# A change to a kernel

A Trainium2 kernel in Tile. Each change is traced through the code before it is run; then its result is given, and at the end why.

## The inputs

From the reference program:

~~~python
D_MODEL = 1024
BATCH = 1
SEQ = 256
DEPTH = 2
N_EVEN = (DEPTH + 1) // 2
N_ODD = DEPTH // 2
POOL_WINDOWS = (2, 4, 8, 16)
POOL_GROUPS = len(POOL_WINDOWS)
POOL_GROUP_DIM = D_MODEL // POOL_GROUPS
SSM_EXPAND = 2
SSM_D_INNER = SSM_EXPAND * D_MODEL
SSM_HEAD_DIM = 64
SSM_N_HEADS = SSM_D_INNER // SSM_HEAD_DIM
SSM_N_GROUPS = 8
SSM_HEADS_PER_GROUP = SSM_N_HEADS // SSM_N_GROUPS
SSM_D_STATE = 128
SSM_CONV = 4
SSM_CHUNK = 128
SSM_BC_DIM = SSM_N_GROUPS * SSM_D_STATE
SSM_CONV_DIM = SSM_D_INNER + 2 * SSM_BC_DIM
SSM_IN_DIM = SSM_D_INNER + SSM_CONV_DIM + SSM_N_HEADS
D_FF_DENSE = 2816
N_EXPERTS = 8
TOP_K = 2
D_FF_EXPERT = 3584
NORM_EPS = 1e-6
SSM_NORM_EPS = 1e-5
DT_MIN = 1e-3
DT_MAX = 1e-1
kernel_name = "hybrid_pool_ssd_moe_trunk"
_drawn_inputs = setup_inputs
def setup_inputs(seed: int = 0) -> dict:
    key = jax.random.key(seed)
    ks = jax.random.split(key, 32)
    f32 = jnp.float32
    def nrm(k, shape, fan_in):
        return jax.random.normal(k, shape, f32) * (fan_in ** -0.5)
    def gain(k, shape):
        return 1.0 + 0.1 * jax.random.normal(k, shape, f32)
    dt0 = jnp.exp(jax.random.uniform(ks[14], (N_ODD, SSM_N_HEADS), f32)
                  * (np.log(DT_MAX) - np.log(DT_MIN)) + np.log(DT_MIN))
    dt_bias = dt0 + jnp.log(-jnp.expm1(-dt0))
    return {
        "x": jax.random.normal(ks[0], (BATCH, SEQ, D_MODEL), f32),
        "pool_norm_w": gain(ks[1], (N_EVEN, D_MODEL)),
        "pool_w": nrm(ks[2], (N_EVEN, POOL_GROUPS, POOL_GROUP_DIM, POOL_GROUP_DIM), POOL_GROUP_DIM),
        "pool_scale": 0.5 + 0.05 * jax.random.normal(ks[3], (N_EVEN, D_MODEL), f32),
        "dense_norm_w": gain(ks[4], (N_EVEN, D_MODEL)),
        "dense_w_gate": nrm(ks[5], (N_EVEN, D_MODEL, D_FF_DENSE), D_MODEL),
        "dense_w_up": nrm(ks[6], (N_EVEN, D_MODEL, D_FF_DENSE), D_MODEL),
        "dense_w_down": nrm(ks[7], (N_EVEN, D_FF_DENSE, D_MODEL), D_FF_DENSE),
        "ssd_norm_w": gain(ks[8], (N_ODD, D_MODEL)),
        "ssd_w_in": nrm(ks[9], (N_ODD, D_MODEL, SSM_IN_DIM), D_MODEL),
        "ssd_conv_w": 0.5 * jax.random.normal(ks[10], (N_ODD, SSM_CONV, SSM_CONV_DIM), f32),
        "ssd_conv_b": 0.02 * jax.random.normal(ks[11], (N_ODD, SSM_CONV_DIM), f32),
        "ssd_dt_bias": dt_bias,
        "ssd_a_log": jnp.log(jax.random.uniform(ks[12], (N_ODD, SSM_N_HEADS), f32, 1.0, 16.0)),
        "ssd_d": gain(ks[13], (N_ODD, SSM_N_HEADS)),
        "ssd_gate_norm_w": gain(ks[15], (N_ODD, SSM_D_INNER)),
        "ssd_w_out": nrm(ks[16], (N_ODD, SSM_D_INNER, D_MODEL), SSM_D_INNER),
        "moe_norm_w": gain(ks[17], (N_ODD, D_MODEL)),
        "moe_w_router": nrm(ks[18], (N_ODD, D_MODEL, N_EXPERTS), D_MODEL),
        "moe_w_gate": nrm(ks[19], (N_ODD, N_EXPERTS, D_MODEL, D_FF_EXPERT), D_MODEL),
        "moe_w_up": nrm(ks[20], (N_ODD, N_EXPERTS, D_MODEL, D_FF_EXPERT), D_MODEL),
        "moe_w_down": nrm(ks[21], (N_ODD, N_EXPERTS, D_FF_EXPERT, D_MODEL), D_FF_EXPERT),
        "final_norm_w": gain(ks[22], (D_MODEL,)),
    }
def setup_inputs(seed=0):
    import zlib
    import numpy as np
    out = dict(_drawn_inputs(seed))
    spreads = {}
    factors = {}
    for name, (base, spread) in spreads.items():
        noise = np.random.default_rng([zlib.crc32(name.encode()), seed]).standard_normal(out[name].shape)
        drawn = base * np.exp(spread * noise) if base else spread * noise
        out[name] = __import__('jax').numpy.asarray(drawn.astype(out[name].dtype))
    for name, factor in factors.items():
        out[name] = (out[name] * factor).astype(out[name].dtype)
    return out
~~~

## The kernel

This version passes the check below. Parts that the changes do not touch are left out, as marked.

~~~python
from contextlib import ExitStack
import concourse.bass as bass
import concourse.tile as tile
from concourse import mybir
from concourse._compat import with_exitstack
F32 = mybir.dt.float32
F32R = mybir.dt.float32r
BF16 = mybir.dt.bfloat16
I32 = mybir.dt.int32
AF = mybir.ActivationFunctionType
ALU = mybir.AluOpType
AX = mybir.AxisListType
P = 128
D = 1024
T = 256
WINDOWS = (2, 4, 8, 16)
NFD = 11
NPAIR = 4
NE = 8
NFB = 7
NEG = -1e30
C_PN, C_GN, C_CB, C_CW, C_DTB, C_AL, C_MN, C_RT = 0, 8, 24, 56, 184, 185, 186, 194
C_ID = 258
C_IOTA, C_INV, C_TRI8 = C_ID + 128, C_ID + 256, C_ID + 260
NCOL = C_ID + 324
B_ID, B_NEG, B_TRI, B_ONE, B_SEL = 0, 128, 256, 384, 512
NBF = 544
NU = 17
NQ = 9
NQA = 15
NU2 = 5
NHT = 2
HALF = P // 2
NWARM = 12
NWARM2 = 3
class Stream:
    def __init__(self, nc, unit, chunks):
        self.nc, self.chunks = nc, chunks
        self.pools, self.of, self.cur, self.total, self.clock = [], {}, [], 0, 0
        self.add_pool(unit, NU)
        self.nd = self.ns = self.nu = 0
        self.raw, self.parts = {}, {}
        self.used = self.live = self.reserve = 0
        self.look, self.hold = 2, 1
    def add_pool(self, pool, n):
        self.pools.append((pool, [0] * n))
        self.total += n
    def get(self, shape, dt=F32):
        self.used += 1
        assert self.used <= self.total, "units"
        pool, times = min((p for p in self.pools if p[1]), key=lambda p: p[1][0])
        times.pop(0)
        t = pool.tile(shape, dt, tag="u", name="u")
        self.of[id(t)] = (t, times)
        return t
    def put(self, *tiles):
        for t in tiles:
            self.clock += 1
            self.of.pop(id(t))[1].append(self.clock)
            self.used -= 1
    def pump(self, to=1 << 30):
        while self.nd < min(len(self.chunks), to):
            if self.total - self.used <= max(0, self.look + self.hold - self.live) + 1 + self.reserve:
                break
            src, scale = self.chunks[self.nd]
            t = self.get([P, src.shape[-1]])
            self.nc.sync.dma_start(t, src)
            self.raw[self.nd] = t
            self.nd += 1
    def ahead(self, to):
        while self.ns < min(to, len(self.chunks)):
            i = self.ns
            src, scale = self.chunks[i]
            n = src.shape[-1]
            if i not in self.raw:
                self.pump(i + 1)
            raw = self.raw.pop(i)
            hi, lo = self.get([P, n], F32R), self.get([P, n], F32R)
            if i == 0:
# ... lines 80 to 84 left out
                self.rest = lambda: (self.nc.vector.tensor_sub(lo[:, D:], raw[:, D:], hi.bitcast(F32)[:, D:]),
                                     self.put(raw))
            elif scale is None:
                self.nc.scalar.activation(hi, raw, AF.Copy)
                self.nc.vector.tensor_sub(lo, raw, hi.bitcast(F32))
            else:
                for p, s in enumerate(range(0, n, D)):
                    c, w = slice(s, s + D), scale[p]
                    self.nc.scalar.activation(hi[:, c], raw[:, c], AF.Copy, scale=w)
# ... lines 94 to 101 left out
    def next(self, k, look=None):
        self.ahead(self.nu + 1 + (self.look if look is None else look))
        hi, lo = self.parts.pop(self.nu)
        self.cur.append((hi, lo))
        self.nu += 1
        return (hi.rearrange("p (k f) -> p k f", k=k), lo.rearrange("p (k f) -> p k f", k=k))
    def done(self, n=1):
        for _ in range(n):
            self.put(*self.cur.pop(0))
        self.live -= n
        self.pump()
@with_exitstack
def trunk_kernel(ctx, tc, x, cols, bands, cbf, rows, dskip, poolw, dgate, dup, ddown, wdt, wxbc, wz, wout,
                 mgate, mup, mdown, out, stop=None):
    nc = tc.nc
    cst = ctx.enter_context(tc.tile_pool(name="cst", bufs=1))
    unit = ctx.enter_context(tc.tile_pool(name="unit", bufs=NU))
    qp = ctx.enter_context(tc.tile_pool(name="qp", bufs=NQ))
    sm = ctx.enter_context(tc.tile_pool(name="sm", bufs=1))
    psA = ctx.enter_context(tc.tile_pool(name="psA", bufs=4, space=bass.MemoryType.PSUM))
    psB = ctx.enter_context(tc.tile_pool(name="psB", bufs=4, space=bass.MemoryType.PSUM))
    ctx.enter_context(tc.manual_schedule())
    mm, act, dve, pool = nc.tensor.matmul, nc.scalar.activation, nc.vector, nc.gpsimd
    def pa(shape=(P, 512), dt=F32):
        return psA.tile(list(shape), dt, tag="a", name="a")
    one_tag = []
    def pb(shape=(P, 512), dt=F32):
        if one_tag:
            return pa(shape, dt)
        return psB.tile(list(shape), dt, tag="b", name="b")
    def q(shape=(P, 512), dt=F32):
        return qp.tile(list(shape), dt, tag="q", name="q")
    small_n = [0]
    def small(shape, dt=F32, bufs=1):
        small_n[0] += 1
        return sm.tile(list(shape), dt, name=f"s{small_n[0]}")
    xs = cst.tile([P, 2, D], F32, name="xs")
    col = cst.tile([P, NCOL], F32, name="col")
    cb = cst.tile([P, NBF], BF16, name="cb")
    rowp = ctx.enter_context(tc.tile_pool(name="rowp", bufs=1))
    def row(i, eng=None, pool=None):
        t = (pool or rowp).tile([P, D], F32, tag="row", name="row")
        (eng or nc.scalar).dma_start(t, bass.AP(tensor=rows.tensor, offset=rows.offset + i * D,
                                                ap=[[0, P], [1, D]]))
        return t
    core_scope = ctx.enter_context(ExitStack())
    padp = core_scope.enter_context(tc.tile_pool(name="padp", bufs=1))
    qap = core_scope.enter_context(tc.tile_pool(name="qap", bufs=NQA))
    def qa(shape=(P, 512), dt=F32):
        return qap.tile(list(shape), dt, tag="qa", name="qa")
    xv = x.rearrange("(t p) d -> p t d", p=P)
    for t in range(2):
        nc.sync.dma_start(xs[:, t], xv[:, t])
    dsk = cst.tile([P, 32], F32, name="dsk")
    chunks = [(poolw, None)]
# ... lines 157 to 162 left out
    for j in range(NPAIR):
        bc, xx = [wxbc[8 + j], wxbc[12 + j]], [wxbc[2 * j], wxbc[2 * j + 1]]
        order += [wz[0], wz[1], wdt] + bc + xx if j == 0 else [wz[2 * j]] + bc + [wz[2 * j + 1]] + xx
    chunks += [(a, None) for a in order]
    for o in range(8):
        chunks.append((wout[o], [col[:, C_GN + 2 * o + e:C_GN + 2 * o + e + 1] for e in range(2)]))
    nbs = NE * NFB
    def gu(src, b):
        return [(src[b // NFB, b % NFB, h], None) for h in range(2)]
# ... lines 172 to 179 left out
    st = Stream(nc, unit, chunks)
    U, free = st.get, st.put
    ident = col[:, C_ID:C_ID + P]
    iota1 = col[:, C_IOTA:C_IOTA + P]
    eps6 = cst.tile([P, 1], F32, name="eps6")
    eps5 = cst.tile([P, 1], F32, name="eps5")
    dve.memset(eps6, 1e-6)
    dve.memset(eps5, 1e-5)
    def table(f):
        act(small([P, 1]), eps6, f)
    def mean_square(src, junk, parts, h, on_act=True):
        c = slice(h * 512, (h + 1) * 512)
        if on_act:
            act(junk[:, c], src[:, c], AF.Square, accum_out=parts[:, h:h + 1])
        else:
            dve.scalar_tensor_tensor(junk[:, c], src[:, c], 1.0, src[:, c], op0=ALU.mult, op1=ALU.mult,
                                     accum_out=parts[:, h:h + 1])
    def rstd(parts):
        s1, rs = small([P, 1]), small([P, 1])
        dve.tensor_add(s1, parts[:, 0:1], parts[:, 1:2])
        act(s1, s1, AF.Sqrt, scale=1.0 / D, bias=eps6)
        dve.reciprocal(rs, s1)
        return rs
    def hilo(hi, lo, src):
        act(hi, src, AF.Copy)
        dve.tensor_sub(lo, src, hi.bitcast(F32))
    def norm(t, w, junk, add):
        parts = small([P, 2])
        for h in range(2):
            add(t, h)
            mean_square(xs[:, t], junk, parts, h)
        rs = rstd(parts)
        for h in range(2):
            c = slice(h * 512, (h + 1) * 512)
            dve.scalar_tensor_tensor(junk[:, c], xs[:, t, c], rs, w[:, c], op0=ALU.mult, op1=ALU.mult)
    def norm_T(t, junk, th, tl):
        for kk in range(2):
            ps = pb((P, 4, P))
            for k in range(4):
                nc.tensor.transpose(ps[:, k], junk[:, (4 * kk + k) * P:(4 * kk + k + 1) * P], ident)
            d = (slice(None), slice(4 * kk, 4 * kk + 4), slice(t * P, (t + 1) * P))
            hilo(th[d], tl[d], ps)
    def wst(ps, wh, wl, f, xh, xl, ks):
        n = len(ks)
        c = slice(f * P, (f + 1) * P)
        for i, k in enumerate(ks):
            mm(ps, wh[:, k, c], xh[:, k], start=i == 0, stop=False)
            mm(ps, wh[:, k, c], xl[:, k], start=False, stop=False)
        for i, k in enumerate(ks):
            mm(ps, wl[:, k, c], xh[:, k], start=False, stop=i == n - 1)
    between = []
    def rows_mm(acc, tiles, start, stop, by_half=False):
        n = len(tiles)
        ops = []
        for i, (lh, ll, wh, wl) in enumerate(tiles):
            ops += [(lh, wh, start and i == 0, False), (ll, wh, False, False)]
        for i, (lh, ll, wh, wl) in enumerate(tiles):
            ops.append((lh, wl, False, stop and i == n - 1))
        for hs in ((0,), (1,)) if by_half else ((0, 1),):
            for a, w, first, last in ops:
                for h in hs:
                    mm(acc[h], a, w[:, h * 512:(h + 1) * 512], start=first, stop=last)
                    if between:
                        between.pop(0)()
    def finish(src):
        for t in range(2):
            nc.sync.dma_start(out.rearrange("(t p) d -> p t d", p=P)[:, t], src[:, t])
    st.look = 4
# ... lines 248 to 263 left out
    pool.memset(warm, 0.0)
    wps = pa()
    for i in range(NWARM):
        mm(wps, warm[:, :P], warm[:, 512:], start=True, stop=True)
    parts2 = [small([P, 2]), small([P, 2])]
    sums, rs2 = [small([P, 1]) for t in range(2)], [small([P, 1]) for t in range(2)]
    def half(t, h):
        c = slice(h * 512, (h + 1) * 512)
        act(hh[:, t, c], xs[:, t, c], AF.Copy, scale=rs2[t])
        return lambda: dve.scalar_tensor_tensor(hl[:, t, c], xs[:, t, c], rs2[t], hh.bitcast(F32)[:, t, c],
                                                op0=ALU.mult, op1=ALU.subtract)
    def root(t):
        dve.tensor_add(sums[t], parts2[t][:, 0:1], parts2[t][:, 1:2])
        act(sums[t], sums[t], AF.Sqrt, scale=1.0 / D, bias=eps6)
    pool.tensor_copy(band[:, :, :144], bandb[:, :, :144])
    pool.tensor_copy(band[:, :, 256:384], bandb[:, :, 144:])
    for h in range(2):
        mean_square(xs[:, 0], xn[:, 0], parts2[0], h, h == 0)
    root(0)
    dve.reciprocal(rs2[0], sums[0])
    lows = [half(0, 0), half(0, 1)]
    mean_square(xs[:, 1], xn[:, 1], parts2[1], 0, False)
    lows[0]()
    mean_square(xs[:, 1], xn[:, 1], parts2[1], 1)
    root(1)
    lows[1]()
# ... lines 290 to 293 left out
    st.ahead(1)
    pps = [[pa((P, T)), pb((P, T))] for g in range(4)]
    for t in range(2):
        for g in range(4):
            for c in range(2):
                ch = slice((2 * g + c) * P, (2 * g + c + 1) * P)
                o = pps[g][c][:, t * P:]
                b = band[:, g, 256:384] if t else band[:, g, :256]
                mm(o, hh[:, t, ch], b, start=t == 0, stop=False)
                mm(o, hl[:, t, ch], b, start=False, stop=t == 1)
# ... lines 304 to 311 left out
    st.rest()
    free(bandu, band, hh, hl)
    pwh, pwl = st.next(8, 0)
    th, tl = U([P, 8, T], F32R), U([P, 8, T], F32R)
    acc = [[pa(), pa()] for t in range(2)]
    for i in range(NWARM2):
        mm(acc[0][0], warm[:, :P], warm[:, 512:], start=True, stop=True)
    def pool_y(t):
        for g in range(4):
            o = acc[t][g // 2][:, (g % 2) * 256:(g % 2) * 256 + 256]
            ph, pl = pTs[g]
            for c in range(2):
                l = slice(t * P, (t + 1) * P)
                mm(o, ph[:, c, l], pwh[:, 2 * g + c], start=c == 0, stop=False)
                mm(o, ph[:, c, l], pwl[:, 2 * g + c], start=False, stop=False)
                mm(o, pl[:, c, l], pwh[:, 2 * g + c], start=False, stop=c == 1)
    def add_pool(t, h):
        s = slice(h * 512, (h + 1) * 512)
        y = qa()
        if t:
            dve.tensor_mul(y, acc[t][h], w_scale[:, s])
        else:
            for i in range(2):
                g = slice(i * 256, i * 256 + 256)
                dve.scalar_tensor_tensor(y[:, g], acc[t][h][:, g], col[:, C_INV + 2 * h + i:C_INV + 2 * h + i + 1],
                                         w_scale[:, h * 512 + i * 256:h * 512 + i * 256 + 256],
                                         op0=ALU.mult, op1=ALU.mult)
        dve.tensor_add(xs[:, t, s], xs[:, t, s], y)
    def add_acc(t, h):
        s = slice(h * 512, (h + 1) * 512)
        dve.tensor_add(xs[:, t, s], xs[:, t, s], acc[t][h])
    if stop == "pool":
        for t in range(2):
            pool_y(t)
            for h in range(2):
                add_pool(t, h)
        return finish(xs)
    pool_y(0)
    norm(0, w_dense, xn[:, 0], add_pool)
# ... lines 351 to 354 left out
    def first_block(t):
        l = slice(t * P, (t + 1) * P)
        ps = pb((P, 2, 256))
        for i, (wh, wl) in enumerate(first):
            for k in range(8):
                a, b = th[:, k, l], tl[:, k, l]
                mm(ps[:, i], a, wh[:, k], start=k == 0, stop=False)
                mm(ps[:, i], a, wl[:, k], start=False, stop=False)
                mm(ps[:, i], b, wh[:, k], start=False, stop=k == 7)
        return ps
    def first_act(ps):
        sil = q((P, 256))
        act(sil, ps[:, 0], AF.Silu)
        dve.tensor_mul(sil, sil, ps[:, 1])
        return sil
# ... lines 370 to 379 left out
    st.done(2)
    acc = [[pa(), pa()] for t in range(2)]
    def down(f, parts, w=None, ts=(0, 1)):
        dh, dl = w or st.next(2)
        for t in ts:
            l = slice(t * P, (t + 1) * P)
            rows_mm(acc[t], [(parts[0][:, c, l], parts[1][:, c, l], dh[:, c], dl[:, c]) for c in range(2)],
                    f == 0, f == NFD - 1, f == NFD - 1)
        if w is None:
            st.done()
    parts = []
    st.look = 2
    for f in range(NFD):
        if f == NFD - 4:
            st.reserve = 5
        if f == NFD - 2:
            st.reserve, st.look = 4, 3
        hh, hl = q((P, 2, T), F32R), q((P, 2, T), F32R)
        if f:
            gps = pb((P, 2, T))
            wh, wl = st.next(8)
            for c in range(2):
# ... lines 402 to 404 left out
            act(sil, gps, AF.Silu)
            ups = pb((P, 2, T))
            wh, wl = st.next(8)
            for c in range(2):
                wst(ups[:, c], wh, wl, c, th, tl, range(8))
            st.done()
            if f == 1:
                ps = pb((P, 2, T))
                for t in range(2):
                    for c in range(2):
# ... lines 415 to 419 left out
        if 1 <= f < NFD - 1:
            down(f - 1, parts[f - 1])
    free(th, tl)
    table(AF.Sqrt)
    thz, tlz = U([P, 8, T], F32R), U([P, 8, T], F32R)
    st.reserve = 2
    last = [st.next(2, 2), st.next(2, 1)]
    for i in range(2):
        down(NFD - 2 + i, parts[NFD - 2 + i], last[i], (0,))
    if stop == "dense":
        for i in range(2):
            down(NFD - 2 + i, parts[NFD - 2 + i], last[i], (1,))
        for t in range(2):
            for h in range(2):
                add_acc(t, h)
        return finish(xs)
    norm(0, w_ssd, xn[:, 0], add_acc)
    down(NFD - 2, parts[NFD - 2], last[0], (1,))
# ... lines 438 to 441 left out
    norm(1, w_ssd, xn[:, 1], add_acc)
    st.reserve, st.look = 2, 2
    th, tl = thz, tlz
    nega = cst.tile([P, 1], F32, name="nega")
    nc.scalar.dma_start(dsk, bass.AP(tensor=dskip.tensor, offset=dskip.offset, ap=[[0, P], [1, 32]]))
    acs3 = padp.tile([96, T], BF16, name="acs3")
    tmaj = padp.tile([P, 2, P], F32, name="tmaj")
    def dt_part():
        wh, wl = st.next(8)
        dps = pb((P, T))
        wst(dps, wh, wl, 0, th, tl, range(8))
        st.done()
# ... lines 454 to 461 left out
        kc = small([P, 8])
        for i, k in enumerate(odd):
            pool.memset(kc[:, i:i + 1], 1.0 / k)
        pool.tensor_scalar(r, e, 2.0, None, op0=ALU.add)
# ... lines 466 to 502 left out
        yield
        ps = pa((P, 2, P))
        for c in range(2):
            nc.tensor.transpose(ps[:, c], stk[:, c * P:(c + 1) * P], ident)
        act(tmaj, ps, AF.Copy)
        yield
    def hb(what, c, j):
        o = what * 32 + 8 * j
        return tmaj[:, c, o:o + 8, None].to_broadcast([P, 8, 64])
    pads = [padp.tile([P, 2, T + 4], F32, name=f"pad{i}") for i in range(2)]
# ... lines 513 to 515 left out
    def xbc_chunk(ct0):
        wh, wl = st.next(8)
        ps = pb((P, 2, T))
        for c in range(2):
            wst(ps[:, c], wh, wl, c, th, tl, range(8))
# ... lines 521 to 534 left out
    def z_tile(zps, t, i, wh, wl):
        l = slice(t * P, (t + 1) * P)
        for k in range(4):
            mm(zps[t], th[:, 4 * i + k, l], wh[:, k], start=i == 0 and k == 0, stop=False)
            mm(zps[t], tl[:, 4 * i + k, l], wh[:, k], start=False, stop=False)
        for k in range(4):
            mm(zps[t], th[:, 4 * i + k, l], wl[:, k], start=False, stop=i == 1 and k == 3)
    def z_chunk(zps, i):
        wh, wl = st.next(4)
        for t in range(2):
            z_tile(zps, t, i, wh, wl)
        st.done()
    yT = {}
    ssq = cst.tile([P, 2, NPAIR], F32, name="ssq")
    def core(j, B, C, X, sz):
        bps = pa((P, 2, P))
        for i in range(2):
            nc.tensor.transpose(bps[:, i], B[:, i, 0:P], ident)
# ... lines 553 to 555 left out
        def x_tokens(c):
            ps = pa((P, 2, 2, P))
            for i in range(2):
                for s in range(2):
                    nc.tensor.transpose(ps[:, i, s], X[i][:, s, c * P:(c + 1) * P], ident)
            xt.append(qa((P, 8, 64)))
            act(xt[c].rearrange("p h d -> p (h d)"), ps.rearrange("p i s d -> p (i s d)"), AF.Copy)
        x_tokens(0)
        yield
        x_tokens(1)
        cbp = pa((P, 2, 2, P))
        for i in range(2):
            for c in range(2):
# ... lines 569 to 579 left out
        W = {}
        for c in range(2):
            for i in range(2):
                g = 2 * j + i
                ps = pa((P, 4, P))
                mm(ps, cb[:, B_ID:B_ID + P], cb[:, None, B_NEG:B_NEG + P].to_broadcast([P, 4, P]),
                   start=True, stop=False)
# ... lines 587 to 595 left out
            yield
        sps = pa((P, 2, 256))
        for i in range(2):
            mm(sps[:, i], bt[:, i], xde[:, 4 * i:4 * i + 4].rearrange("p h d -> p (h d)"), start=True, stop=True)
        S = qa((P, 2, 256))
        act(S, sps, AF.Copy)
        def diag(c):
            yps = pa((P, 8, 64))
            for h in range(8):
                mm(yps[:, h], W[h // 4, c][:, h % 4], xdt[c][:, h], start=True, stop=True)
            return yps
        def gated(c, eng):
            yf = xd[c].rearrange("p h d -> p (h d)")
            eng.tensor_mul(yf, yf, sz[c])
            return lambda: act(sz[c], yf, AF.Square, accum_out=ssq[:, c, j:j + 1])
# ... lines 611 to 613 left out
        yield
        ops = pa((P, 8, 64))
        for i in range(2):
            mm(ops[:, 4 * i:4 * i + 4].rearrange("p h d -> p (h d)"), C[:, i, P:], S[:, i], start=True, stop=True)
        yo = qa((P, 8, 64))
        dve.tensor_mul(yo, ops, hb(3, 1, j))
        pool.tensor_add(xd[1], xd[1], yo)
        square()
# ... lines 622 to 626 left out
        if j % 2 == 0:
            yT[j // 2] = (U([P, 8, T], F32R), U([P, 8, T], F32R))
        yh, yl = yT[j // 2]
        for t in range(2):
            ps = pa((P, 4, P))
            for k in range(4):
                nc.tensor.transpose(ps[:, k], xd[t].rearrange("p h d -> p (h d)")[:, k * P:(k + 1) * P], ident)
            d = (slice(None), slice(4 * (j % 2), 4 * (j % 2) + 4), slice(t * P, (t + 1) * P))
            hilo(yh[d], yl[d], ps)
        square()
    cores = {}
    def step(*js):
        for j in js:
            if j in cores:
                next(cores[j], None)
    for j in range(NPAIR):
        zps = [pb(), pb()]
        if j == 0:
            zw = [st.next(4, 1), st.next(4, 0)]
            for i in range(2):
                z_tile(zps, 0, i, *zw[i])
            norm_T(1, xn[:, 1], th, tl)
            free(xn)
            w_moe = row(3)
            for i in range(2):
# ... lines 652 to 654 left out
            next(dtg)
        else:
            z_chunk(zps, 0)
            if j == 1:
                next(dtg)
            step(j - 2)
        B = xbc_chunk(16 + 2 * j)
# ... lines 662 to 664 left out
        C = xbc_chunk(24 + 2 * j)
# ... lines 666 to 676 left out
        X = []
# ... lines 678 to 683 left out
        cores[j] = core(j, B, C, X, sz)
    free(th, tl)
    rtw = col[:, C_RT:C_RT + 64].rearrange("p (k e) -> p k e", k=8)
    pool.tensor_mul(rtw, rtw, col[:, C_MN:C_MN + 8, None].to_broadcast([P, 8, 8]))
    lg = small([P, 2, 8])
    def add_out(t, h):
        s = slice(h * 512, (h + 1) * 512)
        dve.scalar_tensor_tensor(xs[:, t, s], acc[t][h], rgr[:, t:t + 1], xs[:, t, s], op0=ALU.mult, op1=ALU.add)
    def route_x(t, h):
        s = slice(h * 512, (h + 1) * 512)
        xw = q()
        pool.tensor_mul(xw, xs[:, t, s], w_moe[:, s])
        act(hnh[:, t, s], xw, AF.Copy)
        return lambda eng: eng.tensor_sub(hnl[:, t, s], xw, hnh.bitcast(F32)[:, t, s])
    def route_T(t):
        xT = [q((P, 4, P)), q((P, 4, P))]
        for kk in range(2):
            ps = pa((P, 4, P))
            for k in range(4):
                nc.tensor.transpose(ps[:, k], xs[:, t, (4 * kk + k) * P:(4 * kk + k + 1) * P], ident)
            (act(xT[kk], ps, AF.Copy) if kk else dve.tensor_copy(xT[kk], ps))
        return xT
    def route_l(t, xT):
        lps = pa((P, 8))
        def part(k):
            return lambda: mm(lps, xT[k // 4][:, k % 4], rtw[:, k], start=k == 0, stop=k == 7)
        return lps, [part(k) for k in range(8)]
    def out_proj(o, w=None, ts=(0, 1), by_half=False):
        wh, wl = w or st.next(2)
        yh, yl = yT[o // 4]
        k = [(2 * o + e) % 8 for e in range(2)]
        for t in ts:
            l = slice(t * P, (t + 1) * P)
            rows_mm(acc[t], [(yh[:, k[e], l], yl[:, k[e], l], wh[:, e], wl[:, e]) for e in range(2)],
                    o == 0, o == 7, by_half)
        if w is None:
            st.done()
    tri8 = col[:, C_TRI8:C_TRI8 + 64].rearrange("p (a e) -> p a e", a=8)
# ... lines 722 to 724 left out
    def choose(t):
        other = lg[:, t, None, :].to_broadcast([P, 8, 8])
        own = lg[:, t, :, None].to_broadcast([P, 8, 8])
        dve.tensor_tensor(cgt[:, t], other, own, op=ALU.is_gt)
        dve.tensor_tensor(ceq[:, t], other, own, op=ALU.is_equal)
        dve.tensor_mul(ceq[:, t], ceq[:, t], tri8)
        dve.tensor_add(cgt[:, t], cgt[:, t], ceq[:, t])
        dve.tensor_reduce(rank[:, t], cgt[:, t], axis=AX.X, op=ALU.add)
        dve.tensor_scalar(selb[:, t], rank[:, t], 1.5, None, op0=ALU.is_lt)
    st.reserve, st.look = 2, 2
    acc = [[pb(), pb()] for t in range(2)]
    for o in range(6):
        out_proj(o)
        step(*([NPAIR - 2, NPAIR - 1] if o < 2 else [NPAIR - 1]))
        if o == 3:
            free(*yT[0])
    step(NPAIR - 1)
    core_scope.close()
    unit2 = ctx.enter_context(tc.tile_pool(name="unit2", bufs=NU2))
    htp = ctx.enter_context(tc.tile_pool(name="htp", bufs=NHT))
    st.add_pool(unit2, NU2)
    def U2(shape, dt=F32):
        return unit2.tile(shape, dt, tag="u", name="u")
# ... lines 748 to 752 left out
    last = [st.next(2, 2), st.next(2, 1)]
    hnh, hnl = U([P, 2, D], F32R), U([P, 2, D], F32R)
    for i in range(2):
        out_proj(6 + i, last[i], (0,))
    sq2 = [small([P, 2]) for t in range(2)]
    junk = [q(), q()]
    for h in range(2):
        add_out(0, h)
        act(junk[0], xs[:, 0, h * 512:(h + 1) * 512], AF.Square, accum_out=sq2[0][:, h:h + 1])
    rs2 = [rstd(sq2[0])]
    out_proj(6, last[0], (1,))
# ... lines 764 to 770 left out
    for h in range(2):
        add_out(1, h)
        act(junk[1], xs[:, 1, h * 512:(h + 1) * 512], AF.Square, accum_out=sq2[1][:, h:h + 1])
    free(*yT[1])
    st.hold = 2
    st.done(2)
    if stop == "ssd":
        return finish(xs)
    xT = route_T(1)
    lps1, parts = route_l(1, xT)
    for p in parts:
        p()
    for low in [route_x(1, h) for h in range(2)]:
        low(pool)
    wps = pb()
    def keep_warm(n):
        for i in range(n):
            mm(wps, cb[:, B_ID:B_ID + P], cb[:, :512], start=True, stop=True)
# ... lines 789 to 793 left out
    table(AF.Exp)
    pps = pb((P, 2, 8))
    tri, ones = cb[:, B_TRI:B_TRI + P], cb[:, B_ONE:B_ONE + P]
    mm(pps[:, 0], tri, selb[:, 0], start=True, stop=True)
    mm(pps[:, 1], ones, selb[:, 0], start=True, stop=False)
    mm(pps[:, 1], tri, selb[:, 1], start=False, stop=True)
    cps = pb((P, 8))
    mm(cps, ones, selb[:, 0], start=True, stop=False)
    mm(cps, ones, selb[:, 1], start=False, stop=True)
    pos1 = cst.tile([P, 2, 8], F32, name="pos1")
    dve.tensor_mul(pos1, pps, sel)
    nh, pos_o, pos_e = small([P, 8]), cst.tile([P, 2, 8], F32, name="pos_o"), cst.tile([P, 2, 8], F32, name="pos_e")
# ... lines 806 to 809 left out
    few = cst.tile([P, 8], F32, name="few")
    dve.tensor_scalar(few, cps, HALF + 0.5, None, op0=ALU.is_lt)
    many = cst.tile([P, 8], I32, name="many")
    dve.tensor_scalar(many, cps, HALF + 0.5, None, op0=ALU.is_gt)
    shift = cst.tile([P, P], F32R, name="shift")
    pool.memset(shift.bitcast(F32)[:, HALF:], 0.0)
    pool.tensor_copy(shift[:, :HALF], ident[:, HALF:])
    comb = cst.tile([P, 2, 8, 2], F32, name="comb")
    flag = cst.tile([P, 1], I32, name="flag")
# ... lines 819 to 832 left out
        dve.tensor_scalar(flag, cmx, 128.5, None, op0=ALU.is_gt)
    w_fin = row(4)
    class Pair:
        pass
    def gather(e0, pos, alloc=U):
        pr = Pair()
        pr.D = q((P, 2, 2, P), F32R)
        Dp = pr.D.rearrange("p t e (s a) -> p t e s a", a=2)
        for a in range(2):
            dve.tensor_tensor(Dp[:, :, :, :, a], iota1[:, None, None, :HALF].to_broadcast([P, 2, 2, HALF]),
                              pos[a][:, :, e0:e0 + 2, None].to_broadcast([P, 2, 2, HALF]), op=ALU.is_equal)
        pr.x = [alloc([P, 8, 2, P], F32R) for e in range(2)]
        Dv = pr.D.rearrange("p t e s -> p t (e s)")
        if e0 == 0 and pos[2] is pos1:
            keep_warm(3)
        yield pr
        for kk in range(4):
            ph, pl = pa((P, 2, T)), pb((P, 2, T))
            for src, ps in ((hnh, ph), (hnl, pl)):
                for k in range(2):
                    c = slice((2 * kk + k) * P, (2 * kk + k + 1) * P)
                    for t in range(2):
                        mm(ps[:, k], src[:, t, c], Dv[:, t], start=t == 0, stop=t == 1)
            for e in range(2):
                s = slice(e * P, (e + 1) * P)
                act(pr.x[e][:, 2 * kk:2 * kk + 2, 0], ph[:, :, s], AF.Copy)
            for e in range(2):
                s = slice(e * P, (e + 1) * P)
                dve.tensor_copy(pr.x[e][:, 2 * kk:2 * kk + 2, 1], pl[:, :, s])
            if kk == 0:
                plain = q((P, 2, 2, P))
                dve.tensor_tensor(plain, iota1[:, None, None, :].to_broadcast([P, 2, 2, P]),
                                  pos[2][:, :, e0:e0 + 2, None].to_broadcast([P, 2, 2, P]), op=ALU.is_equal)
            yield pr
        ps = pb((P, 2, 2))
        for e in range(2):
            for i, one_hot in enumerate((pr.D.bitcast(F32), plain)):
                for t in range(2):
                    mm(ps[:, e, i:i + 1], one_hot[:, t, e], comb[:, t, e0 + e, i:i + 1], start=t == 0, stop=t == 1)
        pr.g = small([P, 2, 2])
        dve.tensor_copy(pr.g, ps)
        yield pr
    def transposed_slots(pr, e, dt=None):
        ps = pb((P, 2, P))
        for t in range(2):
            nc.tensor.transpose(ps[:, t], pr.D.bitcast(F32)[:, t, e], ident)
        dt = dt or sm.tile([P, 2, P], F32R, tag="dt", name="dt", bufs=2)
        act(dt, ps, AF.Copy)
        return dt
    def scatter_part(dt, yh, yl, t, h):
        ps = pa() if h else pb()
        mm(ps, dt[:, t], yh[h], start=True, stop=False)
        mm(ps, dt[:, t], yl[h], start=False, stop=True)
        s = slice(h * 512, (h + 1) * 512)
        dve.tensor_add(xs[:, t, s], xs[:, t, s], ps)
    def scatter(dt, yh, yl):
        for t in range(2):
            for h in range(2):
                scatter_part(dt, yh, yl, t, h)
    def gate_out(acc, g, y=None):
        y = y or [q(dt=F32R) for _ in range(4)]
        yh, yl = y[:2], y[2:]
        for h in range(2):
            act(yh[h], acc[h], AF.Copy, scale=g)
            dve.scalar_tensor_tensor(yl[h], acc[h], g, yh[h].bitcast(F32), op0=ALU.mult, op1=ALU.subtract)
        return yh, yl
    todo = []
    def either(e, large, small):
        ready = todo[:]
        todo.clear()
        def products(ops):
            for o in ops:
                mm(*o[:3], start=o[3], stop=o[4], skip_group_check=True)
        def fold(m, low, ps):
            mm(ps, m, low, start=False, stop=True, skip_group_check=True)
        with tc.If(many_r[e] > 0) as branch:
            n = len(large) - 4
            products(large[:n])
            for f, m, low, ps, _ in ready:
                if f != e:
                    fold(m, low, ps)
            products(large[n:])
        with branch.Else():
            n = len(small) - 4
            products(small[:n])
            for f, m, low, ps, _ in ready:
                fold(m, low, ps)
            products(small[n:])
        for t in ready:
            t[-1]()
    shifts = {}
    def later(e, ps, then):
        low = q(dt=F32R)
        act(low, ps, AF.Copy)
        todo.append((e, shifts.get(e, shift), low, ps, then))
    def gmm(ps, b):
        e = b // NFB
        x = pair[e // 2].x[e % 2]
        large, small = [], []
        halves = [st.next(4) for i in range(1 if b == 1 else 2)]
        for i in range(2):
            if i == len(halves):
                either(e, large, small)
                large, small = [], []
                halves.append(st.next(4))
            wh, wl = halves[i]
            ends = [], []
            for k in range(4):
                kk, first, last = 4 * i + k, i == 0 and k == 0, i == 1 and k == 3
                both = x[:, kk].rearrange("p a s -> p (a s)")[:, ::2]
                large += [(ps, x[:, kk, 0], wh[:, k], first, False), (ps, x[:, kk, 1], wh[:, k], False, False)]
                ends[0].append((ps, x[:, kk, 0], wl[:, k], False, last))
                small.append((ps, both, wh[:, k], first, False))
                ends[1].append((ps, both, wl[:, k], False, last))
# ... lines 947 to 950 left out
    pair = {}
    pr = None
    gen = gather(0, (pos_e, pos_o, pos1))
    pair[0] = next(gen)
    combine()
    for _ in range(4):
        next(gen)
    many_r = []
    def load_flag():
        e = len(many_r)
        many_r.append(nc.values_load(many[0:1, e:e + 1], engines=(mybir.EngineType.PE,), min_val=0, max_val=1,
                                     skip_runtime_bounds_check_because="a comparison's result"))
    load_flag()
    st.ahead(st.nu + 2)
    def gate(b):
        ps, sil, e = pa(), q(), b // NFB
        gmm(ps, b)
        def then():
            act(sil, ps, AF.Silu, scale=pair[e // 2].g[:, e % 2, 1:2])
            if b == nbs - 1:
                table(AF.Sqrt)
        later(e, ps, then)
        return sil
    def up(b, sil):
        ps, e = pa(), b // NFB
        gmm(ps, b)
        later(e, ps, lambda: dve.scalar_tensor_tensor(sil, ps, pair[e // 2].g[:, e % 2, 1:2], sil,
                                                      op0=ALU.mult, op1=ALU.mult))
        return sil
    def Tr(h):
        ps = pb((P, 4, P))
        for k in range(4):
            nc.tensor.transpose(ps[:, k], h[:, k * P:(k + 1) * P], ident)
        hx = htp.tile([P, 4, P, 2], F32R, tag="ht", name="ht")
        hilo(hx[:, :, :, 0], hx[:, :, :, 1], ps)
        return hx
    def down_part(b, acc, hx, tiles):
        first, last = b % NFB == 0, b % NFB == NFB - 1
        large, small = [], []
        for ks, (dh, dl) in zip(tiles, [st.next(len(ks)) for ks in tiles]):
            ends = [], []
            for i, k in enumerate(ks):
                both = hx[:, k].rearrange("p s a -> p (s a)")[:, :P]
                for h in range(2):
                    c = slice(h * 512, (h + 1) * 512)
                    s, z = first and k == 0, last and k == 3
                    large.append((acc[h], hx[:, k, :, 0], dh[:, i, c], s, False))
                    small.append((acc[h], both, dh[:, i, c], s, False))
                    ends[0].append((acc[h], hx[:, k, :, 0], dl[:, i, c], False, z))
                    ends[1].append((acc[h], both, dl[:, i, c], False, z))
                for h in range(2):
                    large.append((acc[h], hx[:, k, :, 1], dh[:, i, slice(h * 512, (h + 1) * 512)], False, False))
            large += ends[0]
            small += ends[1]
        if len(tiles) == 1 and len(tiles[0]) == 1:
            large.sort(key=lambda o: o[0] is acc[1])
            small.sort(key=lambda o: o[0] is acc[1])
        either(b // NFB, large, small)
        st.done(len(tiles))
    both = ((0, 1), (2, 3))
    st.reserve = 0
    sil = gate(0)
    next(gen)
    h = up(0, sil)
    pend = gen = acc = None
    for b in range(nbs - 3):
        e, fb = b // NFB, b % NFB
        if e % 2 == 0 and fb == NFB - 4 and e + 2 < NE:
            st.reserve = 2
        if fb == NFB - 2 and e + 1 < NE:
            shifts[e + 1] = q((P, P), F32R)
            act(shifts[e + 1], shift, AF.Copy, scale=few[:, e + 1:e + 2])
        if fb == 2 and e + 1 < NE:
            load_flag()
        if b == 4:
            more = nc.values_load(flag[0:1, 0:1], min_val=0, max_val=1,
                                  skip_runtime_bounds_check_because="a comparison's result")
        sil = gate(b + 1)
        hx = Tr(h)
        if pend is not None:
            scatter(*pend)
            pend = None
        if e % 2 == 1 and fb == 0 and e + 1 < NE:
            gen = gather(e + 1, (pos_e, pos_o, pos1))
            st.reserve = 0
        if gen is not None:
            pair[e // 2 + 1] = next(gen)
            if fb == NFB - 2:
                gen = None
        h = up(b + 1, sil)
        if (b + 1) % NFB == NFB - 1:
            free(pair[e // 2].x[e % 2])
        if fb == 0:
            acc = [pb(), pb()]
            shifts.clear()
        pr = pair[e // 2]
        if fb == NFB - 1:
            dt = transposed_slots(pr, e % 2)
        down_part(b, acc, hx, both)
        if fb == NFB - 1:
            pend = (dt,) + gate_out(acc, pr.g[:, e % 2, 0:1])
    hT = []
    sil = gate(nbs - 2)
    hT.append(Tr(h))
    h = up(nbs - 2, sil)
    sil = gate(nbs - 1)
    h2 = up(nbs - 1, sil)
    hT.append(Tr(h))
    free(pr.x[1])
    dt = transposed_slots(pr, 1)
    down_part(nbs - 3, acc, hT[0], both)
    down_part(nbs - 2, acc, hT[1], both[:1])
    hT.append(Tr(h2))
    down_part(nbs - 2, acc, hT[1], both[1:])
    down_part(nbs - 1, acc, hT[2], both[:1])
    for k in both[1]:
        down_part(nbs - 1, acc, hT[2], ((k,),))
    assert st.nu == len(chunks)
    one_tag.append(1)
    with tc.If(more > 0):
        pos2 = [small([P, 2, 8]) for a in range(3)]
        dve.tensor_scalar(pos2[2], pos1, -128.0, None, op0=ALU.add)
        dve.tensor_scalar(pos2[1], pos2[2], 0.5, None, op0=ALU.mult)
        dve.tensor_scalar(pos2[0], pos2[1], 0.5, None, op0=ALU.add)
        for e in range(NE):
            if e % 2 == 0:
                for pr2 in gather(e, pos2, U2):
                    pass
            acc2 = [pa(), pa()]
            for fb in range(NFB):
                pss = []
                for src in (mgate, mup):
                    ps = pa()
                    for i in range(2):
                        w = U2([P, 4, 512])
                        nc.sync.dma_start(w.rearrange("p k f -> p (k f)"), src[e, fb, i])
                        for k in range(4):
                            kk = 4 * i + k
                            mm(ps, pr2.x[e % 2].bitcast(F32)[:, kk, 0], w[:, k], start=kk == 0, stop=False)
                            mm(ps, pr2.x[e % 2].bitcast(F32)[:, kk, 1], w[:, k], start=False, stop=kk == 7)
                    pss.append(ps)
                h, g = q(), pr2.g[:, e % 2, 1:2]
                act(h, pss[0], AF.Silu, scale=g)
                dve.scalar_tensor_tensor(h, pss[1], g, h, op0=ALU.mult, op1=ALU.mult)
                ps = pb((P, 4, P))
                for k in range(4):
                    nc.tensor.transpose(ps[:, k], h[:, k * P:(k + 1) * P], ident)
                hT2 = q((P, 4, P))
                act(hT2, ps, AF.Copy)
                for i in range(2):
                    w = U2([P, 2, D])
                    nc.sync.dma_start(w.rearrange("p k f -> p (k f)"), mdown[e, fb, i])
                    for k in range(2):
                        kk = 2 * i + k
                        for hf in range(2):
                            mm(acc2[hf], hT2[:, kk], w[:, k, hf * 512:(hf + 1) * 512],
                               start=fb == 0 and kk == 0, stop=fb == NFB - 1 and kk == 3)
            dt2 = transposed_slots(pr2, e % 2, q((P, 2, P), F32R))
            scatter(dt2, *gate_out(acc2, pr2.g[:, e % 2, 0:1]))
    one_tag.clear()
    table(AF.Sqrt)
    y = [U([P, 2, 512], F32R) for h in range(2)]
    yh, yl = gate_out(acc, pr.g[:, 1, 0:1], [y[h][:, i] for i in range(2) for h in range(2)])
    ov = out.rearrange("(t p) d -> p t d", p=P)
    o = U([P, 2, D])
    jk = U([P, 2, D])
    sq = [small([P, 2]) for t in range(2)]
    def final(t, h):
        scatter_part(dt, yh, yl, t, h)
        mean_square(xs[:, t], jk[:, t], sq[t], h)
        if t:
            s = slice(h * 512, (h + 1) * 512)
            pool.tensor_mul(o[:, 1, s], xs[:, 1, s], w_fin[:, s])
    sums, rs = [small([P, 1]) for t in range(2)], [small([P, 1]) for t in range(2)]
    def root(t):
        dve.tensor_add(sums[t], sq[t][:, 0:1], sq[t][:, 1:2])
        act(sums[t], sums[t], AF.Sqrt, scale=1.0 / D, bias=eps6)
    final(0, 0)
    final(0, 1)
    final(1, 0)
    root(0)
    final(1, 1)
    dve.reciprocal(rs[0], sums[0])
    for h in range(2):
        s = slice(h * 512, (h + 1) * 512)
        dve.scalar_tensor_tensor(o[:, 0, s], xs[:, 0, s], rs[0], w_fin[:, s], op0=ALU.mult, op1=ALU.mult)
        nc.sync.dma_start(ov[:, 0, s], o[:, 0, s])
        if h == 0:
            root(1)
            dve.reciprocal(rs[1], sums[1])
    for h in range(2):
        s = slice(h * 512, (h + 1) * 512)
        act(o[:, 1, s], o[:, 1, s], AF.Copy, scale=rs[1])
        nc.sync.dma_start(ov[:, 1, s], o[:, 1, s])
def _columns(v, n):
    return v.reshape(n, P).T
def layout(np, inputs):
    f32 = np.float32
    a = {k: np.asarray(v) for k, v in inputs.items()}
    r = {}
    r["x"] = a["x"].reshape(T, D)
    inv = np.ones((P, 4), f32)
    band = np.zeros((P, 4, 272), f32)
    tt = np.arange(P)[:, None]
    for g, w in enumerate(WINDOWS):
        to = np.arange(T)[None, :]
        cnt = np.minimum(to + 1, w)
        full = (to >= w - 1)
        m = ((tt <= to) & (tt > to - w)).astype(f32) - np.where(tt == to, cnt, 0)
        band[:, g, :144] = np.where(full, m / w, m)[:, :144]
        m = ((tt <= tt.T) & (tt > tt.T - w)).astype(f32) - np.where(tt == tt.T, w, 0)
        band[:, g, 144:] = m / w
        for i in range(w - 1):
            inv[i, g] = f32(1.0) / f32(i + 1)
# ... lines 1165 to 1168 left out
    r["cols"] = np.concatenate([
# ... lines 1170 to 1174 left out
        ident, iota1, inv, tri8], axis=1)
    bf = mybir.dt.np(BF16) if hasattr(mybir.dt, "np") else None
    if bf is None:
        import ml_dtypes
        bf = ml_dtypes.bfloat16
# ... lines 1180 to 1188 left out
    def kf(w, n):
        return w.reshape(8, P, n, 256).transpose(2, 1, 0, 3).reshape(n, P, 2048)
    def kd(w, n):
        return w.reshape(n, 2, P, D).transpose(0, 2, 1, 3).reshape(n, P, 2048)
# ... lines 1193 to 1201 left out
    for k, n in (("mgate", "moe_w_gate"), ("mup", "moe_w_up")):
        r[k] = a[n].reshape(NE, 2, 4, P, NFB, 512).transpose(0, 4, 1, 3, 2, 5).reshape(NE, NFB, 2, P, 2048)
    r["mdown"] = a["moe_w_down"].reshape(NE, NFB, 2, 2, P, D).transpose(0, 1, 2, 4, 3, 5).reshape(NE, NFB, 2, P, 2048)
    return r
_INS = ["x", "cols", "bands", "cbf", "rows", "dskip", "poolw", "dgate", "dup", "ddown", "wdt", "wxbc", "wz", "wout",
        "mgate", "mup", "mdown"]
def kernel(**inputs):
# ... lines 1209 to 1214 left out
    for name in _INS:
        v = np.ascontiguousarray(arrays[name])
        feed[f"in_{name}"] = v
        args.append(nc.dram_tensor(f"in_{name}", v.shape, mybir.dt.from_np(v.dtype), kind="ExternalInput").ap())
    args.append(nc.dram_tensor("out_0", (T, D), F32, kind="ExternalOutput").ap())
# ... lines 1220 to 1224 left out
~~~

## The check

Each version is built for the chip and then run in the instruction-level simulator with its race detector on. The run must end, and the outputs must be finite and agree with the reference within bounds. A version can fail by a data race, a semaphore race, a deadlock, NaN or inf, wrong values, a read of memory that it has not written, or a refusal by the build. The simulator fills memory that was never written with NaN and refuses most reads of bytes that still belong to an earlier tile. Tile gives a tile its slot at its first write; tiles of one tag take their slots in the order in which the code first writes them, while other ready work may be reordered; a deadlock over slots is found when the kernel is built.

## Change 1, to the kernel above

~~~diff
--- before.py
+++ after.py
@@ -885,10 +885,15 @@
         mm(ps, dt[:, t], yl[h], start=False, stop=True)
         s = slice(h * 512, (h + 1) * 512)
         dve.tensor_add(xs[:, t, s], xs[:, t, s], ps)
-    def scatter(dt, yh, yl):
+    def scatter(*ys):
         for t in range(2):
             for h in range(2):
-                scatter_part(dt, yh, yl, t, h)
+                ps = pa() if h else pb()
+                ops = [(dt[:, t], y[h]) for dt, yh, yl in ys for y in (yh, yl)]
+                for i, (d, y) in enumerate(ops):
+                    mm(ps, d, y, start=i == 0, stop=i == len(ops) - 1)
+                s = slice(h * 512, (h + 1) * 512)
+                dve.tensor_add(xs[:, t, s], xs[:, t, s], ps)
     def gate_out(acc, g, y=None):
         y = y or [q(dt=F32R) for _ in range(4)]
         yh, yl = y[:2], y[2:]
@@ -1012,11 +1017,11 @@
     sil = gate(0)
     next(gen)
     h = up(0, sil)
-    pend = gen = acc = None
+    pend, gen, acc, held = [], None, None, None
     for b in range(nbs - 3):
         e, fb = b // NFB, b % NFB
         if e % 2 == 0 and fb == NFB - 4 and e + 2 < NE:
-            st.reserve = 2
+            st.reserve = 3
         if fb == NFB - 2 and e + 1 < NE:
             shifts[e + 1] = q((P, P), F32R)
             act(shifts[e + 1], shift, AF.Copy, scale=few[:, e + 1:e + 2])
@@ -1027,9 +1032,12 @@
                                   skip_runtime_bounds_check_because="a comparison's result")
         sil = gate(b + 1)
         hx = Tr(h)
-        if pend is not None:
+        if len(pend) == 2 or pend and e + 2 >= NE:
             scatter(*pend)
-            pend = None
+            pend = []
+            if held is not None:
+                free(held)
+                held = None
         if e % 2 == 1 and fb == 0 and e + 1 < NE:
             gen = gather(e + 1, (pos_e, pos_o, pos1))
             st.reserve = 0
@@ -1037,6 +1045,8 @@
             pair[e // 2 + 1] = next(gen)
             if fb == NFB - 2:
                 gen = None
+                if e + 3 == NE:
+                    free(hnh, hnl)
         h = up(b + 1, sil)
         if (b + 1) % NFB == NFB - 1:
             free(pair[e // 2].x[e % 2])
@@ -1045,10 +1055,14 @@
             shifts.clear()
         pr = pair[e // 2]
         if fb == NFB - 1:
-            dt = transposed_slots(pr, e % 2)
+            dt = transposed_slots(pr, e % 2, q((P, 2, P), F32R) if e % 2 == 0 and e + 2 < NE else None)
         down_part(b, acc, hx, both)
         if fb == NFB - 1:
-            pend = (dt,) + gate_out(acc, pr.g[:, e % 2, 0:1])
+            y = None
+            if e % 2 == 0 and e + 2 < NE:
+                held = U([P, 4, 512], F32R)
+                y = [held[:, i] for i in range(4)]
+            pend.append((dt,) + gate_out(acc, pr.g[:, e % 2, 0:1], y))
     hT = []
     sil = gate(nbs - 2)
     hT.append(Tr(h))
@@ -1106,7 +1120,7 @@
                             mm(acc2[hf], hT2[:, kk], w[:, k, hf * 512:(hf + 1) * 512],
                                start=fb == 0 and kk == 0, stop=fb == NFB - 1 and kk == 3)
             dt2 = transposed_slots(pr2, e % 2, q((P, 2, P), F32R))
-            scatter(dt2, *gate_out(acc2, pr2.g[:, e % 2, 0:1]))
+            scatter((dt2,) + gate_out(acc2, pr2.g[:, e % 2, 0:1]))
     one_tag.clear()
     table(AF.Sqrt)
     y = [U([P, 2, 512], F32R) for h in range(2)]
~~~

### Trace

1. Diff, hunk by hunk.
 - `scatter(*ys)`: one PSUM tile per (t, h), tags a and b, accumulates all of the given experts before one add into `xs`.
 - `pend, gen, acc, held = [], None, None, None`.
 - `st.reserve = 3` instead of 2 at fb 3 of even e.
 - The call of `scatter` waits for two entries, or for one when `e + 2 >= NE`; then `free(held)`.
 - `free(hnh, hnl)` when `e + 3 == NE`, at fb 5.
 - `transposed_slots` takes a `q` tile for even e below 6.
 - `held = U([P, 4, 512], F32R)` carries the four gated outputs of even e below 6.
 - The branch's call becomes `scatter((dt2,) + gate_out(...))`.

2. `scatter`, operands. For two experts, `ops` has (dt0, yh0[h]), (dt0, yl0[h]), (dt1, yh1[h]), (dt1, yl1[h]). `y[h]` indexes a list of two halves; with `held` those are `held[:, 0]` and `held[:, 1]` for high, 2 and 3 for low, each [P, 512]. One bank takes 512 fp32. `start` comes only at i 0 and `stop` at the last. The Trainium skill's PSUM page says the first matmul clears the bank's bits and later ones accumulate, so the sum is right. The loop variable `y` is local. Comprehension names shadow nothing that is needed.

3. Which trips call it? Appends fall at b=6 (e 0) and b=13 (e 1). At b=14 the length is 2: scatter, then `held` is freed. The same happens at b=20, 27, 28 and b=34, 41, 42. At b=48, e 6 appends one entry; at b=49, e=7 gives 9 >= 8, so it is scattered alone, with `held` None. The loop ends at b=52, with e 7 left for `final`. Every expert is added once.

4. Does tag "q" (9 slots) bear a `dt` that lives from b=6 to b=14? At b=13 the gated outputs need 4. At `gate(15)` in trip 14, with slots given at first write: the next pair's D, `shifts[2]`, `dt`, four y, `h` of up(14), and the new `low` make 9. `sil` is first written only in `then()`, run by the following `either`, after `Tr(h)` and the scatter are issued. The earlier `low` is folded inside `gmm` before the new one is written. `plain` ended at b=12, and pair 0's D at b=13. It fits exactly.

5. Stream units for `held`. Reserve 3 is set at b=3; `held` takes one at b=6; `gather` at b=7 takes two with reserve 0. `free` at b=14 pairs with that `get`, so `of.pop(id(t))` finds it. For e 4, `held` comes at b=34 and is freed at b=42; reserve was set at b=31. The count is closed.

6. `free(hnh, hnl)`: when, and who still reads? `e + 3 == NE` means e=5, and fb=5 means b=40. `gen` began at b=35 with `gather(6, ...)`: yields at b=35 (D), 36 to 39 (the four kk), and 40 (gates). So the pair's reads of `hnh` and `hnl` ended by b=39. Later in program order, however, `with tc.If(more > 0):` runs `for pr2 in gather(e, pos2, U2)` for e 0, 2, 4, 6, and `gather` contains `for src, ps in ((hnh, ph), (hnl, pl))` with `mm(ps[:, k], src[:, t, c], Dv[:, t], ...)`. These reads are traced into the kernel whatever `more` is at run time. Before the change nothing printed freed the two tiles.

7. What does `free` do? It is `st.put`: it pops `of`, appends a clock to `times`, and does `used -= 1`. It emits no release. Tile releases a tile after all of its accessors, so the slots of `hnh` and `hnl` stay taken until the matmuls in the `If`, after b=55. From b=40 the Stream believes in 22 units (17+5), while 20 can be handed out.

8. Does the Stream really use the two phantom units? `pump` breaks when `total - used <= max(0, look + hold - live) + 1 + reserve`, with reserve 0 since b=35, look 2 and `hold = 2`. With no live parts it keeps 5 units spare, with live 4 one. A split in `ahead` takes hi and lo and puts raw: a transient of 2, net 1. Starting from live 2, spare 3: one split goes to 1 at its peak and 2 after; a second goes to 0 at its peak. So `used` climbs to 21 or 22 at the deepest look-ahead. The supply does not run out first: blocks 42 to 55 still need chunks of gate, up and down. Parts of `ahead` (lines 80 to 84, 94 to 101) are left out; the printed branch shows hi, lo taken while raw is held, and `next(...)` with look 2 forces several splits ahead.

9. Does spare space elsewhere save it? Other holders of units are expert x tiles, which are freed late: pair 2's two at b=34 and b=41, pair 3's at its experts' ends. `held` is freed at b=42. All of these are counted in `used`, so `pump` refills those units with raw DMAs. The pool choice, oldest clock first, brings the entries of `hnh` and `hnl` to the front within a few gets.

10. Following it through: some tile of tag "u" gets its first write when every slot of its pool holds prefetched raws, live parts, x tiles, or `hnh`/`hnl`. Raws leave only after a split that needs hi and lo, which stand later in the tag's first-write order; live parts leave only after matmuls that need the following chunks. The only remaining release is that of `hnh`/`hnl`, which needs the `If` body, and that stands after all blocks. The wait closes on itself.

11. Could it instead be a stale read (G)? Only if the slot were handed out before the reads in the `If`; a release that depends on every accessor forbids that. The drawn routing, possibly with `more` 0, does not help, since the dependence is in the traced code.

12. Branch call: `(dt2,) + gate_out(...)` is one triple; `pa() if h else pb()` under `one_tag` gives tag a throughout, four slots with `acc2` holding two until gated. That closes.

13. Weighing: the sums, q slots and `held` counting hold. The fault is `free(hnh, hnl)` before the late `gather` in the `If`, on every schedule. The expected result is a slot deadlock found when the kernel is built; a stale read is the weaker alternative.

Verdict before the run: it deadlocks (chance of passing: 6 in 100).

### Result

The version deadlocked.

~~~text
DeadlockException: Deadlock detected!
Tile u_12925 (needed by I-12927, InstTensorTensor from kernel.py::89) is waiting for a slot of tag 'u' (without tag= or offset=, a tile's tag is its name) of pool 'unit' (bufs=17); all of that tag's slots are held by u_11251, u_12584, u_12674, u_12676, u_12733, u_12735, u_12788, u_12790, u_12854, u_12856, u_12911, u_12913, u_12920, u_12921, u_12924, u_4251, u_4252.
If the tiles on a line above must be live at the same time, raise bufs= for their tag or give some of them another tag.
  line 1234, in kernel: with tile.TileContext(nc) as tc:
~~~

## Trying a fix

Steps 6 and 7 found it: the 17 holders end with `u_4251, u_4252`, likely `hnh` and `hnl`, still owed to the `If`'s `gather`, while `u_12925` at I-12927 waits. `free(hnh, hnl)` has to go, because no block after b=40 precedes their last read.

~~~diff
--- before.py
+++ after.py
@@ -1046,6 +1046,4 @@
             if fb == NFB - 2:
                 gen = None
-                if e + 3 == NE:
-                    free(hnh, hnl)
         h = up(b + 1, sil)
         if (b + 1) % NFB == NFB - 1:
~~~

The Stream again counts `hnh` and `hnl` as used, so `pump` stops before it promises their slots. Experts 0 and 2 already ran with both tiles counted beside `held` and the next pair's x, and expert 4 repeats that load; from b=42 the unit count is the passing kernel's. The residual risk is tag "q", full at nine in trips 14, 28 and 42, but the build had evidently scheduled such trips before it stopped. Chance of passing: 91 in 100.

The patched version passed the check.

The pass confirms the cause: with `free(hnh, hnl)` gone, the build closes. The patch cures the fault for the check (not run on a chip) and gives up only the early return of two units. The cause's "no block after b=40 precedes their last read" is backwards: all of them precede it. Experts 0 and 2 had not "already ran"; the build stopped while ordering.

## Why change 1 failed

The rule comes from Tile's releases: a slot comes back only after the last traced accessor of its tile, even one inside a runtime `If`, while `put` lowers `used` at once. Before the change no printed line freed `hnh` and `hnl`, so by the printed lines `pump` counted both as taken through every block.

On a chip. The build stops while the instructions are being ordered, so no program exists and nothing reaches a chip.

The trace in hindsight. Steps 6 to 8 and 10 decided it: the late `gather` in the `If`, a `put` that releases nothing, two phantom units. The message settles the doubt left by the unseen part of `ahead`, on which step 8 partly rested, and the patched version's pass shows that steps 2 to 5 and 12 hid no second fault that the check finds.

Step 4's count of nine holds: D is that of pair 1, written from b=7, and `h` of up(14) is still to be read by `Tr(h)` when `gate(15)` writes its `low`. Its slip is the place of the earlier fold: the `low` of up(14) is folded by the `either` of `down_part` in trip 13, not inside `gmm`.

Step 9 is false in "at b=34 and b=41": the test `(b + 1) % NFB == NFB - 1` frees pair 2's x tiles in trips 33 and 40. The verdict does not rest on it.

To carry over. When a change hands a tile back to a hand-kept unit count early, search the whole traced program, including bodies under a runtime `If`, for later reads or writes of that tile: the count drops at once, but Tile frees the slot only after the last accessor.
